# A change to a kernel

A Trainium2 kernel in raw Bass. Each change is traced through the code before it is run; then its result is given, and at the end why.

## The inputs

From the reference program:

~~~python
D_MODEL = 2048
BATCH = 1
SEQ = 256
DEPTH = 2
CTX_LEN = 256
GRID_W = 64
N_EVEN = (DEPTH + 1) // 2
N_ODD = DEPTH // 2
ADA_CHUNKS = 6
NORM_EPS = 1e-6
A_WIDTH = D_MODEL // 2
A_HEAD_DIM = 64
A_HEADS = A_WIDTH // (2 * A_HEAD_DIM)
ROPE_BASE = 10000.0
Q_BLOCK = 128
B_WIDTH = D_MODEL - A_WIDTH
B_HEAD_DIM = 64
B_HEADS = B_WIDTH // B_HEAD_DIM
DECAY_LORA = 64
ICLR_LORA = 64
GATE_LORA = 160
GN_EPS = 64e-5
B_COLS = 3 * B_WIDTH + 2 * DECAY_LORA + 2 * ICLR_LORA + GATE_LORA
IN_COLS = 3 * A_WIDTH + B_COLS
CONV_WIDTH = 31
CONV_CH = D_MODEL
D_FF = 4 * D_MODEL
kernel_name = 'hybrid_diffattn_rwkv7_conformer_dit'
~~~

The reference program's inputs, by name, type and shape:

~~~text
x: float32 [1, 256, 2048]
c: float32 [1, 2048]
ctx: float32 [1, 256, 2048]
c_ctx: float32 [2048]
ada_w: float32 [2, 2048, 12288]
ada_b: float32 [2, 12288]
norm1_g: float32 [2, 2048]
norm2_g: float32 [2, 2048]
mlp_w1: float32 [2, 2048, 8192]
mlp_w2: float32 [2, 8192, 2048]
mix_in_w: float32 [1, 2048, 6560]
mix_out_w: float32 [1, 2048, 2048]
q_norm_g: float32 [1, 64]
k_norm_g: float32 [1, 64]
lambda_q1: float32 [1, 64]
lambda_k1: float32 [1, 64]
lambda_q2: float32 [1, 64]
lambda_k2: float32 [1, 64]
subln_g: float32 [1, 128]
shift_mu: float32 [1, 3488]
decay_w0: float32 [1, 2, 1024]
decay_up: float32 [1, 2, 64, 1024]
iclr_a0: float32 [1, 2, 1024]
iclr_up: float32 [1, 2, 64, 1024]
gate_up: float32 [1, 160, 1024]
k_k: float32 [1, 1024]
k_a: float32 [1, 1024]
r_k: float32 [1, 16, 64]
gn_w: float32 [1, 1024]
gn_b: float32 [1, 1024]
conv_pw1_w: float32 [1, 2048, 4096]
conv_pw1_b: float32 [1, 4096]
conv_dw_w: float32 [1, 31, 2048]
conv_dw_b: float32 [1, 2048]
conv_ln_g: float32 [1, 2048]
conv_ln_b: float32 [1, 2048]
conv_pw2_w: float32 [1, 2048, 2048]
conv_pw2_b: float32 [1, 2048]
~~~

## The kernel

This version passes the check below. Parts that the changes do not touch are left out, as marked.

~~~python
from contextlib import ExitStack
import itertools
import numpy as np
import concourse.bass as bass
from concourse import mybir
ALU = mybir.AluOpType
ACT = mybir.ActivationFunctionType
F32 = mybir.dt.float32
F32R = mybir.dt.float32r
AX_X = mybir.AxisListType.X
P = 128
D = 2048
KT = D // P
SEQ = 256
TOK = 512
# ... lines 16 to 20 left out
HEADS = 8
HD = 64
# ... lines 23 to 28 left out
TAPS = 31
# ... lines 30 to 73 left out
class Steps:
    def __init__(self, eng, sem):
        self.eng, self.sem, self.base, self.n = eng, sem, 0, 0
    def inc(self, ins):
        ins.then_inc(self.sem, 1)
        self.n += 1
    def wait(self):
        self.eng.wait_ge(self.sem, self.base + self.n)
    def link(self, ins):
        self.inc(ins)
        self.wait()
# ... lines 85 to 96 left out
(C_MR, C_MK, C_MV, C_A0, C_A1, C_KK, C_KA, C_RK, C_GW, C_GB) = range(10)
C_HR, C_OR, C_OKA = 10, 13, 16
# ... lines 99 to 109 left out
class Pass:
    def __init__(self, reg, off):
        self.reg, self.off = reg, off
    def n(self, per, c=0):
        return self.reg * per + (self.off * per + c)
    def ds(self, n, first=0):
        return bass.ds(self.reg * n + (self.off * n + first), n)
    def next(self):
        return Pass(self.reg, self.off + 1)
    def last(self):
        return Pass(self.reg, self.off - 1)
# ... lines 121 to 128 left out
        sb("blk", P, P)
        sb("table", P, HEADS, C_N)
        sb("cur", P, C_N)
# ... lines 132 to 144 left out
        sb("t12", P, 2, TOK)
        sb("a", P, 2, TOK)
        sb("kd", P, 2, TOK)
        sb("lw", P, 2, 4, P)
# ... lines 149 to 190 left out
def build_trunk(nc, a, out):
    with ExitStack() as top:
        def sb(stack, name, shape, dt=F32):
            return stack.enter_context(nc.sbuf_tensor(name, shape, dt))
        def sem(name):
            return top.enter_context(nc.semaphore(name))
# ... lines 197 to 199 left out
        ps = top.enter_context(nc.psum_tensor("ps", [P, 8, NB], F32))
# ... lines 201 to 207 left out
        part = line[:, 2:4, :]
# ... lines 209 to 211 left out
        ident = sb(top, "ident_t", [P, P])
# ... lines 213 to 222 left out
        epsc = sb(top, "epsc", [P, 2])
# ... lines 224 to 253 left out
        rw, at = rwkv_memory(nc)
# ... lines 255 to 288 left out
        dve_s, act_s = sem("dve_steps"), sem("act_steps")
# ... lines 290 to 298 left out
        def send(sp, src, n, before, between=None):
# ... lines 300 to 349 left out
        def pe_product(pe, m, groups, before_chunk=None, bank_free=None):
            for c in range(NCH):
# ... lines 352 to 355 left out
                for g, (stationary, wc, x_hi, x_lo, dst, opens) in enumerate(groups):
                    if c == 0 and bank_free:
                        bank_free(g)
                    for kk in range(CHUNK):
                        k = c * CHUNK + kk
                        first, last = k == 0, k == KT - 1
# ... lines 362 to 387 left out
        def pe_transposes(pe, n0, src, tiles):
            per = NB // (tiles * P)
            for i in range(KT // per):
# ... lines 391 to 393 left out
                for j in range(per):
                    for t in range(tiles):
                        k = i * per + j
                        o = (j * tiles + t) * P
                        tr = pe.transpose(ps[:, n % 4, o:o + P], src[:, t, k * P:(k + 1) * P], ident[:, :])
                tr.then_inc(tr_ps, 1)
        def pe_first_turns(pe, k0, k1):
            for k in range(k0, k1):
                if k >= 4:
                    pe.wait_ge(xt_ok, k - 3)
                for t in range(4):
                    tr = pe.transpose(ps[:, k % 4, t * P:(t + 1) * P], xn4[:, t, k * P:(k + 1) * P], ident[:, :])
                tr.then_inc(tr_ps, 1)
# ... lines 407 to 410 left out
        def dve_first_columns(dve, steps, p):
            dve.wait_ge(col_ps, 2 * p + 2)
            for st in range(2):
                for o in (4 * p, 16 + 4 * p):
                    ins = nc.vector.tensor_tensor(mcol[:, 32 * st + o:32 * st + o + 4], ps[:, 6, COLS + 32 * st + o:COLS + 32 * st + o + 4],
# ... lines 416 to 419 left out
            steps.wait()
# ... lines 421 to 424 left out
            steps.wait()
# ... lines 426 to 466 left out
        def act_deviation(act, steps, q):
            squares_at[q] = steps.base + steps.n
            act.wait_ge(norm_sum, q)
            nc.scalar.activation(small[:, 4:6], small[:, 0:2], ACT.Sqrt, scale=1.0 / D, bias=epsc[:, 0:1]).then_inc(norm_std, 1)
# ... lines 471 to 506 left out
        def act_stats(act, q, x, xn, tiles):
# ... lines 508 to 511 left out
            nc.scalar.activation(small[:, 4:4 + tiles], small[:, 0:tiles], ACT.Sqrt, scale=1.0 / D,
                                 bias=epsc[:, 0:1]).then_inc(norm_std, 1)
# ... lines 514 to 532 left out
        def gate_bias(pool, l, c):
            pool.dma_start(gate[:, :], a["ada_b"][l:l + 1, c * D:(c + 1) * D].to_broadcast([P, D])).then_inc(gate_in, 16)
        def gate_part(pool, n, l, c, g):
# ... lines 536 to 538 left out
            pool.dma_start(gate[:, :], mod_d[l, g:g + 1, c * D:(c + 1) * D].to_broadcast([P, D]), accum_op=ALU.add).then_inc(gate_in, 16)
# ... lines 540 to 596 left out
        def piece_step(dve, n):
            b, k = divmod(n, KT)
            acc, scale = macc[b % 3], s32[:, k, 0:1]
            dve.wait_ge(piece_in[n % M_BUF], 16 * (n // M_BUF + 1))
            if k == 0:
                if b >= 3:
                    dve.wait_ge(mrow_ps, b - 2)
                nc.vector.tensor_scalar(acc, piece[n % M_BUF], scale, None, ALU.mult).then_inc(macc_ok, 1)
# ... lines 605 to 650 left out
        def turn_root(act, n):
# ... lines 652 to 654 left out
            nc.scalar.activation(turn_std, turn_ss, ACT.Sqrt, scale=1.0 / HD, bias=epsc[:, 0:1]).then_inc(at_std, 1)
# ... lines 656 to 660 left out
        def turn_rows(dve, steps, n):
# ... lines 662 to 681 left out
            steps.wait()
            steps.link(nc.vector.tensor_tensor(groups, groups, over(cos), ALU.mult))
            nc.vector.tensor_tensor(rows, rows, turn[:, :, :], ALU.add).then_inc(at_rp, 1)
        def turn_tables(dve, steps):
            dve.wait_ge(at_cst, 16 * 9)
            halves = lambda t, h: t.rearrange("p t (x h d) -> p t x h d", h=2, d=HD // 4)[:, :, :, h, :]
            for cos, sin, gain in ((cos_q, sin_q, gain_q), (cos_k, sin_k, gain_k)):
# ... lines 689 to 693 left out
                steps.wait()
        def lambda_sums(dve, steps):
# ... lines 696 to 699 left out
            steps.wait()
# ... lines 701 to 710 left out
        rws = {n: sem("rw_" + n) for n in (
            "cst", "cst2", "lora", "init", "in", "gin", "k", "sq", "nrm_ps", "nrm", "a_ps", "a", "z_ps", "lw",
            "cum_ps", "cum", "v", "prod", "tr_ps", "tr", "sc_ps", "sc", "mb", "mt_d", "mbt_ps", "mt_a", "z_lev", "zz", "off_ps", "off_a", "off_d", "th", "th1",
            "rh_ps", "rh", "u_ps", "u", "o_ps", "o", "st_ps", "sp", "epi_ps", "om", "sqo", "pr",
            "g_ps", "y", "bv", "khd")}
# ... lines 716 to 722 stand in the diff
            return rw["scl"] if b else rw["scc"]
        TRB = [3, 6, 0, 1, 3]
# ... lines 725 to 730 stand in the diff
        LAT = [False, False, True, True]
        def bc(x, n):
            return x.rearrange("p d (o t) -> p d o t", o=1).to_broadcast([P, x.shape[1], n, x.shape[2]])
# ... lines 734 to 740 left out
        def rwkv_pool(pool, first):
            R = rw["rkv"]
            def load_inputs(x):
# ... lines 744 to 749 left out
                pool.dma_start(R[:, 0, 1, 1:SEQ + 1], rwkv_d[x.ds(P), SEQ:TOK]).then_inc(rws["in"], 16)
# ... lines 751 to 769 left out
        def act_lora_loads(act):
            for j, r0 in enumerate((WL0, AL0)):
                act.dma_start(lora_in[:, j, :, 1:SEQ + 1], rwkv_d[r0:r0 + P, :].rearrange("p (s t) -> p s t", s=2)).then_inc(rws["lora"], 16)
            act.dma_start(gate_rows[:, 0, 1:SEQ + 1], rwkv_d[GL0:GL0 + P, SEQ:TOK]).then_inc(rws["lora"], 16)
            act.dma_start(gate_rows[0:32, 1, 1:SEQ + 1], rwkv_d[GL0 + P:GL0 + GATE, SEQ:TOK]).then_inc(rws["lora"], 16)
        def act_lora_squash(act):
            W = rws
            act.wait_ge(W["init"], 1)
            nc.scalar.activation(rw["th"][:, 0, :], rw["t12"][:, 0, :], ACT.Tanh).then_inc(W["cst2"], 1)
# ... lines 779 to 781 left out
            nc.scalar.activation(rw["sg"][:, 0, :], rw["t12"][:, 1, 0:SEQ], ACT.Sigmoid).then_inc(W["cst2"], 1)
            nc.scalar.activation(rw["sg"][0:32, 1, :], rw["t12"][0:32, 1, SEQ:TOK], ACT.Sigmoid).then_inc(W["cst2"], 1)
# ... lines 784 to 791 left out
                    src = src.rearrange("p (l d n) -> p l d n", l=LEVELS, d=2)
                act.dma_start(dst, src).then_inc(rws["cst"], 16)
        def rwkv_act(act, steps, attention):
# ... lines 795 to 801 stand in the diff
                    nc.scalar.activation(rw["a"][:, d, :], ps[:, prep_bank(x, d), :], ACT.Sigmoid,
                                         bias=rw["cur"][:, C_A0 + d:C_A0 + d + 1]).then_inc(W["a"], 1)
            def decays(x):
                for d in range(2):
# ... lines 806 to 813 stand in the diff
                    act.wait_ge(W["cum_ps"], x.n(4, n + 1))
                    src = ps[:, prep_bank(x, 5 + n), 0:2 * (P + 1)].rearrange("p (t s) -> p t s", t=2)
                    nc.scalar.activation(rw["ep"][:, d, 2 * pr:2 * pr + 2, :], src, ACT.Exp, scale=-C_DECAY)
                    nc.scalar.activation(rw["en"][:, d, 2 * pr:2 * pr + 2, :], src, ACT.Exp, scale=C_DECAY).then_inc(W["cum"], 1)
            def turned(x):
                for n, dst in enumerate([rw["vt"][:, :, :], rw["kht"][:, 0, :, :], rw["bht"][:, 0, :, :],
                                         rw["kht"][:, 1, :, :], rw["bht"][:, 1, :, :]]):
# ... lines 821 to 831 stand in the diff
                    h = own_half(e)
                    ins = nc.scalar.activation(rw["zz"][h, b, :, :].rearrange("p (i c) s -> p i c s", c=2),
                                               pair_scores(b)[h, :, :, h].rearrange("p c i s -> p i c s"), ACT.Copy)
                ins.then_inc(W["zz"], 1)
            def corners(x, h):
                act.wait_ge(W["off_ps"], x.n(8, h + 1))
                nc.scalar.activation(rw["nt"][:, h, :, :], ps[:, NTB[h], 0:4 * HB].rearrange("p (c s) -> p c s", c=4), ACT.Copy,
                                     scale=-1.0).then_inc(W["off_a"], 1)
# ... lines 840 to 853 left out
            def corner_out(x, b):
                act.wait_ge(W["off_ps"], x.n(8, 6 + 2 * b))
# ... lines 856 to 862 stand in the diff
                    level_values(x, k)
                    if k >= NT_DVE - 2:
# ... lines 865 to 869 left out
            def scan(x, last):
                for c in range(4):
# ... lines 872 to 884 left out
                    elif c == 2:
                        if not last:
                            exponentials(x.next(), (0, 1))
                    else:
                        if not last:
                            exponentials(x.next(), (2, 3))
# ... lines 891 to 899 stand in the diff
                scan(x, last)
            p0 = Pass(0, 0)
            def norm_and_exponentials():
                key_norm(p0)
                exponentials(p0, range(4))
            attention(lambda: rates(p0), lambda: decays(p0), norm_and_exponentials)
# ... lines 906 to 913 left out
        def dve_tables(dve, steps):
            W, V = rws, nc.vector
            R, T, cur = rw["rkv"], rw["table"], rw["cur"]
# ... lines 917 to 921 left out
            steps.wait()
# ... lines 923 to 930 left out
            steps.wait()
# ... lines 932 to 936 left out
            steps.wait()
        def dve_lora(dve, steps, part):
            W, V = rws, nc.vector
            R, T, cur = rw["rkv"], rw["table"], rw["cur"]
# ... lines 941 to 946 left out
            if part == 0:
                dve.wait_ge(W["lora"], 64)
                shift(two(rw["t12"][:, 0, :]), lora_in[:, 0, :, :], two(kd0), cur[:, 0:1], cur[:, 4:5]).then_inc(W["init"], 1)
                dve.wait_ge(W["init"], 1)
            elif part == 1:
                steps.inc(shift(two(rw["al"][:, :]), lora_in[:, 1, :, :], two(kd0), cur[:, 1:2], cur[:, 5:6]))
                steps.wait()
            elif part == 2:
                steps.inc(shift(rw["t12"][:, 1, 0:SEQ], gate_rows[:, 0, :], kd0[:, 0:SEQ], cur[:, 2:3], cur[:, 6:7]))
                steps.wait()
            else:
                shift(rw["t12"][0:32, 1, SEQ:TOK], gate_rows[0:32, 1, :], kd0[0:32, 0:SEQ], cur[0:32, 3:4], cur[0:32, 7:8]).then_inc(W["init"], 1)
# ... lines 959 to 963 left out
        def rwkv_dve(dve, steps, attention):
            W = rws
            V = nc.vector
            R, T, cur = rw["rkv"], rw["table"], rw["cur"]
            two = lambda x: x.rearrange("p (s t) -> p s t", s=2)
            kd0 = rw["kd"][:, 0, :]
            t12 = rw["t12"]
# ... lines 971 to 979 left out
            def shift_half(dst, n):
                steps.wait()
                steps.inc(V.tensor_scalar(dst, dst, cur[:, C_HR + n:C_HR + n + 1], None, ALU.mult))
            def shift_mix(dst, src, tmp, n):
                steps.wait()
# ... lines 985 to 1003 left out
            def shift_value(x, part):
                if part == 0:
                    steps.wait()
                    shift_sum(two(kd1), R[:, 2, :, :])
                elif part == 1:
# ... lines 1009 to 1031 stand in the diff
                dve.wait_ge(W["cum"], x.n(4, 2 * d + 2))
                en = rw["en"][:, d, :, IN[d]:IN[d] + P]
                steps.inc(V.tensor_tensor(rw["kh"][:, d, :, :], four(rw["kd"][:, d, :]), en, ALU.mult))
                steps.wait()
                V.tensor_tensor(rw["bh"][:, d, :, :], four(rw["a"][:, d, :]), en, ALU.mult).then_inc(W["khd"], 1)
            def scaled_queries(x):
                for d in range(2):
                    ep = rw["ep"][:, d, :, :]
                    steps.inc(V.tensor_tensor(rw["kx"][:, d, :, 0, :], four(rw["kk"][:, :]), ep[:, :, EX[d]:EX[d] + P], ALU.mult))
                    if d == 1:
                        steps.wait()
                    ins = V.tensor_tensor(rw["kx"][:, d, 2:4, 1, :], two(rw["r"][:, :]), ep[:, 2:4, IN[d]:IN[d] + P], ALU.mult)
                    if d == 0:
                        steps.inc(ins)
                ins.then_inc(W["prod"], 1)
            def chunk_decays(x):
                for c in range(3):
                    for d in range(2):
                        ins = V.tensor_tensor(rw["pm"][:, d, c, 0:1], rw["ep"][:, d, SCAN[d][c], EN[d]:EN[d] + 1],
                                              rw["en"][:, d, SCAN[d][c + 1], ST[d]:ST[d] + 1], ALU.mult)
                        steps.inc(ins)
            def mask_scores(x, c):
                for inst in range(4):
# ... lines 1055 to 1057 left out
                    if LAT[c]:
                        ins = V.tensor_tensor(rw["scl"][:, c - 2, inst, :].rearrange("p (q t) -> p q t", q=4),
                                              ps[:, SCB[n], :].rearrange("p (q t) -> p q t", q=4), m, ALU.mult)
                    else:
                        ins = V.tensor_tensor(rw["scc"][:, c, inst, :].rearrange("p (q t) -> p q t", q=2),
# ... lines 1063 to 1077 left out
            def own_blocks(x, b):
                dve.wait_ge(W["z_lev"], x.n(NS, NS - 1 + b))
                h = own_half(1)
                V.tensor_copy(rw["tt"][h, 2 * b:2 * b + 2, :, h].rearrange("p c i s -> p i c s"),
                              ps[h, ZB[b], :].rearrange("p (i c s) -> p i c s", c=2, s=HB)).then_inc(W["off_d"], 1)
            def turned_blocks(x, b):
                dve.wait_ge(W["off_ps"], x.n(8, 4 + 3 * b))
                V.tensor_copy(rw["zt"][:, b, :, :], ps[:, MB[b], 0:4 * HB].rearrange("p (j s) -> p j s", s=HB)).then_inc(W["off_d"], 1)
            def corner_out(x, b):
                dve.wait_ge(W["off_ps"], x.n(8, 6 + 2 * b))
# ... lines 1088 to 1103 stand in the diff
            def with_bonus(x):
                steps.wait()
                dve.wait_ge(W["bv"], x.n(1, 1))
                steps.inc(V.tensor_tensor(t12[:, 0, 0:SEQ], t12[:, 0, 0:SEQ], rw["bv"][:, :], ALU.add))
            def gated(x):
                steps.wait()
                dve.wait_ge(W["g_ps"], x.n(1, 2))
                V.tensor_tensor(yT[:, x.ds(1, HEADS), :], t12[:, 0:1, 0:SEQ], ps[:, EPI:EPI + 1, 0:SEQ], ALU.mult).then_inc(W["y"], 1)
            def bonus_sum(x):
                steps.inc(V.tensor_copy(rw["gn"][:, :], cur[:, C_GW:C_GB + 1]))
                steps.inc(V.tensor_tensor(t12[:, 1, 0:SEQ], rw["kd"][:, 0, SEQ:TOK], rw["kd"][:, 1, SEQ:TOK], ALU.add))
            def bonus_product(x):
                steps.wait()
# ... lines 1117 to 1143 stand in the diff
                    elif k == 7:
                        bonus_product(x)
                    elif k == 8:
                        chunk_decays(x)
                    elif k == 9:
# ... lines 1149 to 1167 left out
            def scan(x, last):
                for c in range(4):
                    dve.wait_ge(W["u_ps"], x.n(4, c + 1))
                    V.tensor_tensor(rw["u"][:, :, :], ps[:, 6, 0:4 * HD].rearrange("p (t s) -> p t s", t=4), rw["rh"][:, :, :],
# ... lines 1172 to 1179 stand in the diff
                    if c:
                        steps.link(V.tensor_tensor(new, src, old, ALU.add))
                        src = new
# ... lines 1183 to 1187 left out
                        corner_out(x, 1)
                    if c == 0 and not last:
                        dve.wait_ge(W["bv"], x.n(1, 1))
# ... lines 1191 to 1200 stand in the diff
            def outputs(x):
                dve.wait_ge(W["o_ps"], x.n(2, 2))
                steps.link(V.tensor_tensor(rw["o"][:, P:SEQ], ps[:, 2, 0:P], rw["o"][:, P:SEQ], ALU.add))
                V.tensor_tensor(rw["o"][:, 0:P], ps[:, 2, P:SEQ], rw["o"][:, 0:P], ALU.add).then_inc(W["o"], 1)
            def body(x, first, last):
# ... lines 1206 to 1217 stand in the diff
                    current(p0)
# ... lines 1219 to 1228 stand in the diff
            scaled_keys(p0, 0)
            scaled_keys(p0, 1)
            scaled_queries(p0)
            body(p0, True, False)
            for i in range(1, HEADS - 1):
# ... lines 1234 to 1241 stand in the diff
            gated(p7)
        def rwkv_pe(pe, attention):
            W = rws
            R = rw
            half = lambda h: slice(h * HD, (h + 1) * HD)
            def rates(x, bank_free):
                pe.wait_ge(W["in"], x.n(96, 96))
                bank_free()
                for d in range(2):
                    pe.matmul(ps[:, prep_bank(x, d), :], R["aup"][half(d), :], R["al"][half(d), :], start=True, stop=True).then_inc(W["a_ps"], 1)
            def decays(x, d):
                pe.wait_ge(W["a"], x.n(2, d + 1))
                for t in range(4):
                    mm = pe.matmul(ps[:, prep_bank(x, 2 + d), t * P:(t + 1) * P], R["th"][0:HD + 1, d, t * P:(t + 1) * P], R["wup"][0:HD + 1, d, :],
                                   start=True, stop=True)
# ... lines 1257 to 1264 stand in the diff
                if n == 1:
                    pe.wait_ge(W["nrm"], x.n(1, 1))
                if n >= 2:
                    pe.wait_ge(W["cum"], x.n(4, n - 1))
# ... lines 1269 to 1272 left out
            def turn(x, n):
# ... lines 1274 to 1277 left out
                if n == 4:
                    pe.wait_ge(W["tr"], x.n(5, 1))
                d, src = (n - 1) // 2, R["kh"] if n % 2 else R["bh"]
                for t in range(4):
                    tile = R["v"][:, t * P:(t + 1) * P] if n == 0 else src[:, d, t, :]
                    tr = pe.transpose(ps[:, TRB[n], t * P:(t + 1) * P], tile, ident[:, :])
                tr.then_inc(W["tr_ps"], 1)
            def scores(x, c, first):
                if c == 0:
                    pe.wait_ge(W["prod"], x.n(1, 1))
                    pe.wait_ge(W["tr"], x.n(5, 3))
                if c == 1:
                    pe.wait_ge(W["tr"], x.n(5, 5))
# ... lines 1291 to 1299 left out
            def free_of_scores(x, b):
                pe.wait_ge(W["sc"], x.n(16, max(m for m in range(16) if SCB[m] == b) + 1))
# ... lines 1302 to 1342 left out
            def corner_half(x, b):
                pe.wait_ge(W["zz"], x.n(NS + 2, NS + 1 + b))
                pe.wait_ge(W["off_d"], x.n(6, 1 + b))
# ... lines 1346 to 1363 left out
            def corner(x, b):
                pe.wait_ge(W["off_a"], x.n(6, 3 + b))
                pe.wait_ge(W["off_d"], x.n(6, 3 + 2 * b))
# ... lines 1367 to 1374 left out
            def mean(x):
                pe.wait_ge(W["o"], x.n(2, 2))
# ... lines 1377 to 1383 stand in the diff
                pe.matmul(ps[:, EPI, 0:SEQ], R["gup"][:, 0, :], R["sg"][:, 0, :], start=True, stop=False)
                pe.matmul(ps[:, EPI, 0:SEQ], R["gup"][0:32, 1, :], R["sg"][0:32, 1, :], start=False, stop=True).then_inc(W["g_ps"], 1)
            def bonus(x):
                pe.wait_ge(W["pr"], x.n(1, 1))
                pe.wait_ge(W["y"], x.n(1, 1))
# ... lines 1389 to 1401 stand in the diff
                for k in range(1, NS):
                    if k >= NT_DVE:
                        turn_last(x, k - NT_DVE)
                    if k < NT_DVE:
                        update(x, k)
                    if k in (2, 3):
# ... lines 1408 to 1413 stand in the diff
                update(x, NS - 1)
                corner_half(x, 0)
# ... lines 1416 to 1423 left out
            def outputs_of(c):
# ... lines 1425 to 1432 left out
                mm.then_inc(W["o_ps"], 1)
            def scan(x, last):
# ... lines 1435 to 1437 left out
                for c in range(4):
# ... lines 1439 to 1448 left out
                    if c == 0 and not last:
                        rates(x.next(), bonus_read)
                    elif c == 1:
                        if not last:
                            decays(x.next(), 1)
# ... lines 1454 to 1459 stand in the diff
                    if c % 2 == 0:
                        pe.wait_ge(W["off_a"], x.n(6, 5 + c // 2))
                        pe.wait_ge(W["off_d"], x.n(6, 4 + c))
# ... lines 1463 to 1479 left out
                            pe.wait_ge(W["o"], x.n(2, 1))
                        outputs_of(c)
# ... lines 1482 to 1491 stand in the diff
                if not last:
                    for n in range(5):
                        turn(x.next(), n)
            def body(x, first, last):
                inverse(x, first)
                scan(x, last)
            p0, p7 = Pass(0, 0), Pass(0, HEADS - 1)
            def first_rates():
# ... lines 1500 to 1503 left out
                rates(p0, lambda: pe.wait_ge(at_e, 4 * HEADS))
            def first_decays():
                decays(p0, 0)
                decays(p0, 1)
            def first_norm():
                key_norm(p0)
                decay_sums(p0, 0)
# ... lines 1511 to 1516 stand in the diff
            body(p0, True, False)
            for i in range(1, HEADS - 1):
                body(Pass(0, i), False, False)
            body(p7, False, True)
# ... lines 1521 to 1526 stand in the diff
        M_MLP1 = M_PW2 + 4
        B_OFF = Q_ALL
# ... lines 1529 to 1563 left out
        def late_step(dve, n):
            b, k = divmod(n, KT)
            acc, scale = lacc[:, b % 2, :], cvec[:, 3, k:k + 1]
            dve.wait_ge(late_in[n % L_BUF], 16 * (n // L_BUF + 1))
            if k == 0:
                if b >= 2:
                    dve.wait_ge(mrow_ps, ADA_M + b - 1)
                nc.vector.tensor_scalar(acc, lpiece[n % L_BUF], scale, None, ALU.mult).then_inc(macc_ok, 1)
# ... lines 1572 to 1645 left out
        def act_rest(act, steps):
# ... lines 1647 to 1683 left out
            for n in range(8):
# ... lines 1685 to 1689 left out
                for j in range(4):
                    src = ps[:, 4 + 2 * (n % 2) + j // 2, (j % 2) * SEQ:(j % 2 + 1) * SEQ]
                    bias = col_of("pw1b", (n % 2) * KT + 4 * b + j)
# ... lines 1693 to 1708 left out
            nc.scalar.activation(tmpa[:, 0, 0:SEQ], ps[:, 7, 0:SEQ], ACT.Sqrt, scale=1.0 / D, bias=epsc[:, 0:1]).then_inc(cstd_ok, 1)
# ... lines 1710 to 1723 left out
        def dve_rest(dve, steps):
            V = nc.vector
            stage_end(dve, 3)
            def modulation_columns():
# ... lines 1728 to 1730 left out
                steps.wait()
# ... lines 1732 to 1734 left out
                steps.wait()
# ... lines 1736 to 1809 left out
            def tap(f, t):
# ... lines 1811 to 1813 left out
                else:
                    dve.wait_ge(steps.sem, done[f])
                    ins = V.scalar_tensor_tensor(out=cu[:, f, :], in0=x, scalar=wt, in1=cu[:, f, :], op0=ALU.mult, op1=ALU.add)
                steps.inc(ins)
                done[f] = steps.base + steps.n
            def convolved():
                steps.wait()
# ... lines 1821 to 2066 left out
        def _(act):
# ... lines 2068 to 2114 left out
            A = at
# ... lines 2116 to 2124 left out
            def exponentials(i, ns):
                for n in ns:
# ... lines 2127 to 2129 left out
                    nc.scalar.activation(A["e"][:, n, :], ps[:, SC_BANKS[n], :], ACT.Exp, scale=HD ** -0.5,
                                         bias=A["st"][:, 28 + n:29 + n], accum_out=A["st"][:, 32 + n:33 + n]).then_inc(at_e, 1)
# ... lines 2132 to 2147 left out
            def attention(first_rates, first_decays, first_exponentials):
                keys(0)
                for n in range(HEADS + 1):
                    if n < HEADS:
                        exponentials(n, (0, 1, 2))
                    if n:
                        first_turned(n - 1)
                    if n == HEADS:
                        first_decays()
                    if n < HEADS:
                        exponentials(n, (3,))
                    if n:
                        squares(n - 1)
                    if n + 1 < HEADS:
                        keys(n + 1)
                    if n:
                        root(n - 1)
                    if n == 5:
                        act_lora_squash(act)
                    elif n == 3:
                        act_constant_loads(act)
                    if n == HEADS:
                        first_exponentials()
                    if n < HEADS:
                        act_ada(act, 0, (n + Q_AT) * NB, n + Q_AT, 0, n * 16, 0)
                    if n == HEADS - 1:
                        first_rates()
# ... lines 2175 to 2177 left out
        def _(dve):
# ... lines 2179 to 2238 left out
            A = at
# ... lines 2240 to 2282 left out
            def attention(first_rows, first_keys, first_unit_keys):
                queries(0)
                for n in range(HEADS + 1):
                    if n < HEADS:
                        maxima(n)
                    if n >= 2:
                        rows_out(n - 2)
                    if n:
                        second_turned(n - 1)
                    if n == HEADS:
                        first_keys()
                    if n < HEADS:
                        first_map(n)
                        second_map(n)
                    if n + 1 < HEADS:
                        queries(n + 1)
                    if n:
                        outputs(n - 1)
                    if 1 <= n <= 4:
                        dve_lora(dve, steps, n - 1)
                    elif 5 <= n <= 7:
                        first_rows(n)
                    if n == 6:
                        dve_lora_ones(dve)
                rows_out(HEADS - 1)
                first_unit_keys()
# ... lines 2309 to 2311 left out
        def _(pe):
# ... lines 2313 to 2315 left out
            for q in range(ADA_A):
                for c in range(NCH):
                    pe_ada_chunk(pe, q, q, c, q % 2, q - 1 if q >= 2 else None)
                if q == 1:
# ... lines 2320 to 2325 left out
                    for k in range(KT):
                        tr = pe.transpose(ps[:, 7, k * TAPS:(k + 1) * TAPS], dwr[:, k * P:(k + 1) * P], ident[0:TAPS, 0:TAPS])
# ... lines 2328 to 2359 left out
            A = at
            def turned(i):
# ... lines 2362 to 2371 left out
                for t in range(4):
                    tr = pe.transpose(ps[:, 0, t * P:(t + 1) * P], k[:, t, :], ident[:, :])
                tr.then_inc(at_tp, 1)
                for t in range(2):
                    tr = pe.transpose(ps[:, 1, t * P:(t + 1) * P], q[:, t, :], ident[:, :])
# ... lines 2377 to 2387 left out
            def maps_turned(i):
                for t in range(2):
                    pe.wait_ge(at_p, i * 2 + (t + 1))
                    for k in range(4):
                        tr = pe.transpose(ps[:, k // 2, (k % 2) * SEQ + t * P:(k % 2) * SEQ + (t + 1) * P],
# ... lines 2393 to 2405 left out
            def outputs_turned(i):
                pe.wait_ge(at_on, i + 1)
                for t in range(2):
                    tr = pe.transpose(ps[:, 5, SEQ + t * P:SEQ + (t + 1) * P], A["on"][:, t, :], ident[:, :])
                tr.then_inc(at_ot, 1)
            def attention(first_rates, first_decays, first_norm):
                turned(0)
                for n in range(HEADS + 1):
                    if n < HEADS:
                        scores(n)
                    if n >= 2:
                        outputs_turned(n - 2)
                    if n < HEADS:
                        weights(n, 0)
                        weights(n, 1)
                    if n:
                        maps_turned(n - 1)
                    if n < HEADS:
                        weights(n, 2)
                    if n == HEADS:
                        first_decays()
                    if n:
                        values(n - 1)
                    if n + 1 < HEADS:
                        turned(n + 1)
                    if n < HEADS:
                        weights(n, 3)
                    if n == HEADS - 1:
                        first_rates()
                first_norm()
                outputs_turned(HEADS - 1)
# ... lines 2437 to 2455 left out
~~~

## The check

Each version is built for the chip and then run in the instruction-level simulator with its race detector on. The run must end, and the outputs must be finite and agree with the reference within bounds. A version can fail by a data race, a semaphore race, a deadlock, NaN or inf, wrong values, a read of memory that it has not written, or a refusal by the build. The simulator fills memory that was never written with NaN and refuses most reads of bytes that still belong to an earlier tile. The race detector takes semaphore waits and drains, with what follows from them, as order. Queue order serves between TensorE's matmuls and transposes, except in the row-tile case below; on another engine it does not order a compute instruction's write after an earlier compute instruction's read, whatever the distance. It also counts as data races, when nothing orders them, two engines on one PSUM bank and 32-partition quadrant, reads included; two matmuls from different row tiles of one tiling mode into one bank and quadrant; and two Pool instructions in which different Q7 cores both read or both write the same 16 partitions, the cores being counted from each operand's start partition. A wait on an engine's compute instruction covers its earlier compute instructions. Most reads of SBUF or PSUM bytes last written under another tensor's name are refused, padding included.

## Change 1, to the kernel above

~~~diff
--- before.py
+++ after.py
@@ -716,7 +716,7 @@
         ZB, MB, GB, NTB = [0, 3], [7, 4], [6, 2], [4, 7]
         NT_DVE = 2 * (LEVELS - 1)
         NS = 2 * LEVELS
-        SCB = [7, 2, 6, 0, 1, 3, 4, 7, 2, 6, 1, 3, 4, 7, 2, 6]
+        SCB = [7, 4, 6, 0, 1, 3, 2, 7, 4, 6, 1, 3, 2, 7, 4, 6]
         late_half = lambda d: slice((1 - d) * HB, (2 - d) * HB)
         own_half = lambda d: slice(d * HB, (d + 1) * HB)
         def pair_scores(b):
@@ -725,6 +725,10 @@
         EPI = 5
         PREP = [5, 7, 5, 7, 5, 7, 5, 7, 5]
         FIRST_PREP = [2, 7, 2, 7, 2, 7, 2, 7, 2]
+        def norm_bank(x):
+            return 2 if x.off == 0 else 4
+        def norm_back_bank(x):
+            return 7 if x.off == 0 else 4
         def prep_bank(x, n):
             return (FIRST_PREP if x.off == 0 else PREP)[n]
         RHB = [0, 1]
@@ -795,7 +799,7 @@
             W = rws
             four = lambda b: ps[:, b, :].rearrange("p (t s) -> p t s", t=4)
             def rates(x):
-                act.wait_ge(W["k"], x.n(1, 1))
+                act.wait_ge(W["k"], x.n(2, 1))
                 nc.scalar.activation(rw["t12"][:, 0, :], rw["k"][:, :], ACT.Square, scale=rw["cur"][:, C_KK:C_KK + 1]).then_inc(W["sq"], 1)
                 for d in range(2):
                     act.wait_ge(W["a_ps"], x.n(2, d + 3))
@@ -806,8 +810,8 @@
                     act.wait_ge(W["z_ps"], x.n(2, d + 3))
                     nc.scalar.activation(rw["lw"][:, d, :, :], four(prep_bank(x, 2 + d)), ACT.Sigmoid).then_inc(W["lw"], 1)
             def key_norm(x):
-                act.wait_ge(W["nrm_ps"], x.n(1, 1))
-                nc.scalar.activation(rw["t12"][:, 1, :], ps[:, prep_bank(x, 4), :], ACT.Sqrt).then_inc(W["nrm"], 1)
+                act.wait_ge(W["nrm_ps"], x.n(2, 1))
+                nc.scalar.activation(rw["t12"][:, 1, 0:8], ps[:, norm_bank(x), 0:8], ACT.Sqrt).then_inc(W["nrm"], 1)
             def exponentials(x, ns):
                 for n in ns:
                     d, pr = n // 2, n % 2
@@ -821,11 +825,11 @@
                     act.wait_ge(W["tr_ps"], x.n(5, n + 1))
                     nc.scalar.activation(dst, four(TRB[n]), ACT.Copy, scale=-1.0 if n in (2, 4) else 1.0).then_inc(W["tr"], 1)
             def deviation_squares(x):
-                act.wait_ge(W["om"], x.n(1, 1))
+                act.wait_ge(W["om"], x.n(2, 1))
                 nc.scalar.activation(rw["t12"][:, 0, 0:SEQ], rw["o"][:, :], ACT.Square).then_inc(W["sqo"], 1)
             def deviation(x):
-                act.wait_ge(W["epi_ps"], x.n(3, 3))
-                nc.scalar.activation(rw["t12"][:, 0, SEQ:TOK], ps[:, EPI, SEQ:TOK], ACT.Sqrt, scale=1.0 / HD, bias=epsc[:, 1:2]).then_inc(W["sqo"], 1)
+                act.wait_ge(W["epi_ps"], x.n(4, 3))
+                nc.scalar.activation(rw["t12"][:, 0, SEQ:SEQ + 4], ps[:, EPI, SEQ:SEQ + 4], ACT.Sqrt, scale=1.0 / HD, bias=epsc[:, 1:2]).then_inc(W["sqo"], 1)
             def packed(x, b):
                 act.wait_ge(W["sc"], x.n(16, 8 * b + 8))
                 for e in range(2):
@@ -856,7 +860,6 @@
                 nc.scalar.activation(rw["tt"][own_half(1), 2 * b:2 * b + 2, 2:4, late_half(1)].rearrange("p c i s -> p i c s"),
                                      ps[own_half(1), GB[b], 0:4 * HB].rearrange("p (i c s) -> p i c s", c=2, s=HB), ACT.Copy).then_inc(W["off_a"], 1)
             def inverse(x):
-                packed(x, 1)
                 corners(x, 0)
                 corners(x, 1)
                 for k in range(NT_DVE):
@@ -891,9 +894,10 @@
                 if not last:
                     turned(x.next())
             def body(x, first, last):
+                packed(x, 0)
                 if not first:
                     deviation_squares(x.last())
-                packed(x, 0)
+                packed(x, 1)
                 if not first:
                     deviation(x.last())
                 inverse(x)
@@ -1009,23 +1013,27 @@
                     shift_half(two(kd1), 2)
                 else:
                     shift_mix(two(rw["v"][:, :]), R[:, 2, :, :], two(kd1), 2).then_inc(W["v"], 1)
-            def decayed_keys(x):
-                dve.wait_ge(W["k"], x.n(1, 1))
+            def decayed_keys(x, part):
+                dve.wait_ge(W["k"], x.n(2, 1))
                 dve.wait_ge(W["v"], x.n(1, 2))
                 dve.wait_ge(W["a"], x.n(2, 2))
-                steps.link(V.tensor_scalar(rw["kd"][:, :, :], rw["a"][:, :, :], cur[:, C_KA:C_KA + 1], cur[:, C_OKA:C_OKA + 1], ALU.mult, ALU.add))
+                if part == 0:
+                    steps.inc(V.tensor_scalar(rw["kd"][:, :, :], rw["a"][:, :, :], cur[:, C_KA:C_KA + 1], cur[:, C_OKA:C_OKA + 1], ALU.mult, ALU.add))
+                    return
+                steps.wait()
                 kb = rw["k"][:, :].rearrange("p (o t) -> p o t", o=1).to_broadcast([P, 2, TOK])
                 steps.inc(V.tensor_tensor(rw["kd"][:, :, :], rw["kd"][:, :, :], kb, ALU.mult))
-            def key_scale(x, h):
-                if h == 0:
-                    dve.wait_ge(W["nrm"], x.n(1, 1))
-                    steps.link(V.tensor_scalar(t12[:, 1, :], t12[:, 1, :], 1e-12, None, ALU.max))
-                o = slice(h * SEQ, (h + 1) * SEQ)
-                steps.inc(V.reciprocal(t12[:, 0, o], t12[:, 1, o]))
+            def key_scale(x):
+                dve.wait_ge(W["nrm"], x.n(1, 1))
+                steps.link(V.tensor_scalar(t12[:, 1, 0:8], t12[:, 1, 0:8], 1e-12, None, ALU.max))
+                steps.link(V.reciprocal(t12[:, 1, 8:16], t12[:, 1, 0:8]))
+                V.tensor_copy(t12[:, 0, :].rearrange("p (j s) -> p j s", s=HD),
+                              t12[:, 1, 8:16].rearrange("p (j o) -> p j o", o=1).to_broadcast([P, 8, HD])).then_inc(W["k"], 1)
             def unit_keys(x):
                 steps.wait()
+                dve.wait_ge(W["nrm_ps"], x.n(2, 2))
                 steps.link(V.scalar_tensor_tensor(out=rw["kk"][:, :], in0=rw["k"][:, :], scalar=cur[:, C_KK:C_KK + 1],
-                                                  in1=t12[:, 0, :], op0=ALU.mult, op1=ALU.mult))
+                                                  in1=ps[:, norm_back_bank(x), :], op0=ALU.mult, op1=ALU.mult))
                 kkb = rw["kk"][:, :].rearrange("p (o t) -> p o t", o=1).to_broadcast([P, 2, TOK])
                 steps.link(V.tensor_tensor(rw["a"][:, :, :], rw["a"][:, :, :], kkb, ALU.mult))
             def scaled_keys(x, d):
@@ -1088,16 +1096,19 @@
                 V.tensor_copy(rw["tt"][own_half(0), 2 * b:2 * b + 2, 0:2, late_half(0)].rearrange("p c i s -> p i c s"),
                               ps[own_half(0), GB[b], 0:4 * HB].rearrange("p (i c s) -> p i c s", c=2, s=HB)).then_inc(W["off_d"], 1)
             def centred(x):
-                dve.wait_ge(W["epi_ps"], x.n(3, 2))
+                dve.wait_ge(W["epi_ps"], x.n(4, 2))
                 dve.wait_ge(W["o"], x.n(2, 2))
                 V.scalar_tensor_tensor(out=rw["o"][:, :], in0=ps[:, EPI, 0:SEQ], scalar=-1.0 / HD, in1=rw["o"][:, :],
                                        op0=ALU.mult, op1=ALU.add).then_inc(W["om"], 1)
-            def group_scale(x, h):
+            def group_scale(x):
                 dve.wait_ge(W["sqo"], x.n(2, 2))
-                steps.inc(V.reciprocal(t12[:, 1, h * P:(h + 1) * P], t12[:, 0, SEQ + h * P:SEQ + (h + 1) * P]))
+                steps.link(V.reciprocal(t12[:, 0, SEQ + 4:SEQ + 8], t12[:, 0, SEQ:SEQ + 4]))
+                V.tensor_copy(t12[:, 1, 0:SEQ].rearrange("p (j s) -> p j s", s=HD),
+                              t12[:, 0, SEQ + 4:SEQ + 8].rearrange("p (j o) -> p j o", o=1).to_broadcast([P, 4, HD])).then_inc(W["om"], 1)
             def normalised(x):
                 steps.wait()
-                steps.inc(V.tensor_tensor(t12[:, 0, 0:SEQ], rw["o"][:, :], t12[:, 1, 0:SEQ], ALU.mult))
+                dve.wait_ge(W["epi_ps"], x.n(4, 4))
+                steps.inc(V.tensor_tensor(t12[:, 0, 0:SEQ], rw["o"][:, :], ps[:, EPI, SEQ:TOK], ALU.mult))
             def affine(x):
                 steps.wait()
                 steps.inc(V.tensor_scalar(t12[:, 0, 0:SEQ], t12[:, 0, 0:SEQ], rw["gn"][:, 0:1], rw["gn"][:, 1:2], ALU.mult, ALU.add))
@@ -1117,27 +1128,26 @@
                 V.scalar_tensor_tensor(out=t12[:, 1, 0:SEQ], in0=t12[:, 1, 0:SEQ], scalar=cur[:, C_RK:C_RK + 1],
                                        in1=rw["r"][:, :], op0=ALU.mult, op1=ALU.mult).then_inc(W["pr"], 1)
             def bonus_values(x):
-                dve.wait_ge(W["epi_ps"], x.n(3, 1))
+                dve.wait_ge(W["epi_ps"], x.n(4, 1))
                 V.tensor_tensor(rw["bv"][:, :], ps[:, EPI, SEQ:TOK], rw["v"][:, SEQ:TOK], ALU.mult).then_inc(W["bv"], 1)
             def inverse(x, first, last):
                 for c in range(3):
                     mask_scores(x, c)
-                    if c == 0 and not first:
+                    if c == 1 and not first:
                         centred(x.last())
                 mask_scores(x, 3)
                 for k in range(NS):
                     masked(x, k)
                     if not first:
                         if k == 1:
-                            group_scale(x.last(), 0)
-                            group_scale(x.last(), 1)
-                        elif k == 2:
+                            group_scale(x.last())
+                        elif k == 3:
                             normalised(x.last())
-                        elif k == 3:
+                        elif k == 4:
                             affine(x.last())
-                        elif k == 4:
+                        elif k == 5:
                             with_bonus(x.last())
-                        elif k == 5:
+                        elif k == 6:
                             gated(x.last())
                     if k == 6:
                         bonus_sum(x)
@@ -1172,8 +1182,6 @@
                                     ALU.add).then_inc(W["u"], 1)
                     if c == 3:
                         break
-                    if c == 2 and not last:
-                        key_scale(x.next(), 0)
                     dve.wait_ge(W["st_ps"], x.n(3, c + 1))
                     src = ps[:, 3, 0:2 * HD].rearrange("p (d s) -> p d s", d=2)
                     new, old = sp[:, c % 2, :, :], sp[:, 1 - c % 2, :, :]
@@ -1191,10 +1199,12 @@
                         for part in range(3):
                             shift_value(x.next(), part)
                     if c == 1 and not last:
-                        decayed_keys(x.next())
+                        key_scale(x.next())
+                        decayed_keys(x.next(), 0)
                     if c == 2:
                         if not last:
-                            key_scale(x.next(), 1)
+                            decayed_keys(x.next(), 1)
+                            unit_keys(x.next())
                         dve.wait_ge(W["o_ps"], x.n(2, 1))
                         V.tensor_copy(rw["o"][:, :], ps[:, 2, 0:SEQ]).then_inc(W["o"], 1)
                         dve.wait_ge(W["o"], x.n(2, 1))
@@ -1206,12 +1216,11 @@
                 inverse(x, first, last)
                 scan(x, last)
                 if not last:
-                    unit_keys(x.next())
                     scaled_keys(x.next(), 0)
                     scaled_keys(x.next(), 1)
+                    dve.wait_ge(W["o_ps"], x.n(2, 2))
+                    scaled_queries(x.next())
                 outputs(x)
-                if not last:
-                    scaled_queries(x.next())
             p0, p7 = Pass(0, 0), Pass(0, HEADS - 1)
             def first_rows(n):
                 if n == 5:
@@ -1219,10 +1228,12 @@
                 for part in range(3):
                     (shift_key, shift_query, shift_value)[n - 5](p0, part)
             def first_unit_keys():
-                key_scale(p0, 0)
-                key_scale(p0, 1)
-                unit_keys(p0)
-            attention(first_rows, lambda: decayed_keys(p0), first_unit_keys)
+                key_scale(p0)
+            def first_keys():
+                decayed_keys(p0, 0)
+                decayed_keys(p0, 1)
+            attention(first_rows, first_keys, first_unit_keys)
+            unit_keys(p0)
             stage_end(dve, 2)
             dve.wait_ge(W["cst"], 64)
             steps.link(V.memset(rw["tt"][:, :, :, :], 0.0))
@@ -1234,8 +1245,7 @@
                 body(Pass(0, i), False, False)
             body(p7, False, True)
             centred(p7)
-            group_scale(p7, 0)
-            group_scale(p7, 1)
+            group_scale(p7)
             normalised(p7)
             affine(p7)
             with_bonus(p7)
@@ -1257,8 +1267,20 @@
                 mm.then_inc(W["z_ps"], 1)
             def key_norm(x):
                 pe.wait_ge(W["sq"], x.n(1, 1))
-                pe.wait_ge(W["lw"], x.n(2, 1))
-                pe.matmul(ps[:, prep_bank(x, 4), :], R["blk"][:, :], R["t12"][:, 0, :], start=True, stop=True).then_inc(W["nrm_ps"], 1)
+                if x.off == 0:
+                    pe.wait_ge(W["lw"], x.n(2, 1))
+                else:
+                    pe.wait_ge(W["off_d"], x.last().n(6, 5))
+                for t in range(4):
+                    mm = pe.matmul(ps[:, norm_bank(x), 2 * t:2 * t + 2], R["t12"][:, 0, t * P:(t + 1) * P], R["blk"][:, 0:P:HD], start=True, stop=True)
+                mm.then_inc(W["nrm_ps"], 1)
+            def key_back(x):
+                if x.off == 0:
+                    pe.wait_ge(W["cum"], x.n(4, 3))
+                pe.wait_ge(W["k"], x.n(2, 2))
+                for t in range(4):
+                    tr = pe.transpose(ps[:, norm_back_bank(x), t * P:(t + 1) * P], R["t12"][:, 0, t * P:(t + 1) * P], ident[:, :])
+                tr.then_inc(W["nrm_ps"], 1)
             def decay_sums(x, n):
                 d, pr = n // 2, n % 2
                 pe.wait_ge(W["lw"], x.n(2, 2))
@@ -1377,7 +1399,14 @@
                 pe.matmul(ps[:, EPI, 0:SEQ], R["blk"][:, :], R["o"][:, :], start=True, stop=True).then_inc(W["epi_ps"], 1)
             def variance(x):
                 pe.wait_ge(W["sqo"], x.n(2, 1))
-                pe.matmul(ps[:, EPI, SEQ:TOK], R["blk"][:, :], R["t12"][:, 0, 0:SEQ], start=True, stop=True).then_inc(W["epi_ps"], 1)
+                for t in range(2):
+                    mm = pe.matmul(ps[:, EPI, SEQ + 2 * t:SEQ + 2 * t + 2], R["t12"][:, 0, t * P:(t + 1) * P], R["blk"][:, 0:P:HD], start=True, stop=True)
+                mm.then_inc(W["epi_ps"], 1)
+            def scale_back(x):
+                pe.wait_ge(W["om"], x.n(2, 2))
+                for t in range(2):
+                    tr = pe.transpose(ps[:, EPI, SEQ + t * P:SEQ + (t + 1) * P], R["t12"][:, 1, t * P:(t + 1) * P], ident[:, :])
+                tr.then_inc(W["epi_ps"], 1)
             def gates(x):
                 pe.wait_ge(W["gin"], x.n(32, 32))
                 pe.wait_ge(W["sqo"], x.n(2, 2))
@@ -1389,13 +1418,13 @@
                 pe.matmul(ps[:, EPI, SEQ:TOK], R["blk"][:, :], R["t12"][:, 1, 0:SEQ], start=True, stop=True).then_inc(W["epi_ps"], 1)
             def inverse(x, first):
                 for c in range(4):
-                    if c == 0 and not first:
+                    if c == 1 and not first:
                         mean(x.last())
                     scores(x, c, first)
-                    if c == 2 and not first:
-                        variance(x.last())
                 opened(x, 0)
                 update(x, 0)
+                if not first:
+                    variance(x.last())
                 corners(x, 0)
                 corners(x, 1)
                 opened(x, 1)
@@ -1408,6 +1437,8 @@
                         opened_corner(x, k - 2)
                     if k == 1 and not first:
                         gates(x.last())
+                    elif k == 2 and not first:
+                        scale_back(x.last())
                     elif k == 8:
                         bonus(x)
                 update(x, NS - 2)
@@ -1454,6 +1485,7 @@
                     elif c == 2:
                         if not last:
                             decay_sums(x.next(), 0)
+                            key_back(x.next())
                     elif c == 3 and not last:
                         decay_sums(x.next(), 3)
                     pe.wait_ge(W["rh"], x.n(4, c + 1))
@@ -1482,10 +1514,8 @@
                     if c == 0:
                         corner(x, 1)
                         if not last:
+                            key_norm(x.next())
                             decays(x.next(), 0)
-                    elif c == 1:
-                        if not last:
-                            key_norm(x.next())
                     elif c == 2:
                         if not last:
                             decay_sums(x.next(), 2)
@@ -1511,6 +1541,7 @@
             attention(first_rates, first_decays, first_norm)
             for n in range(1, 4):
                 decay_sums(p0, n)
+            key_back(p0)
             stage_end(pe, 2)
             for n in range(5):
                 turn(p0, n)
@@ -1521,6 +1552,7 @@
             mean(p7)
             variance(p7)
             gates(p7)
+            scale_back(p7)
         M_OUT, M_MLP0 = MIX_M, MIX_M + 4
         M_PW1 = M_MLP0 + 32
         M_PW2 = M_PW1 + 8
~~~

### Trace

**1. The hunks in order.**
- `SCB` exchanges PSUM banks 2 and 4 at indices 1, 6, 8, 12 and 14.
- `norm_bank` gives 2 for pass 0 and 4 otherwise. `norm_back_bank` gives 7 or 4.
- ACT: `k`, `nrm_ps` and `om` become two per pass, `epi_ps` four. The roots shrink to 8 and 4 columns. `packed(x, 1)` moves before `deviation`.
- DVE: `decayed_keys` splits into parts. `key_scale` and `group_scale` work on narrow columns and then broadcast into `t12`. `unit_keys` and `normalised` read PSUM.
- DVE order: `centred` moves to c=1, the epilogue steps move to k=1, 3, 4, 5, 6, `key_scale` goes to scan c=1, `unit_keys` to c=2, and `scaled_queries` before `outputs`.
- PE: `key_norm` and `variance` give token-major sums. `key_back` and `scale_back` are new transposes. `mean` moves to c=1, `variance` after `update(x, 0)`, `key_norm` to the end of scan c=0, and `key_back` to c=2.

**2. Is the new arithmetic the same?** `key_norm` takes `t12[:, 0, t*P:(t+1)*P]` (128 channels by 128 tokens) as the stationary operand and `blk[:, 0:P:HD]`, columns 0 and 64, as the moving one. The Trainium skill's tensor engine page gives lhsT.T @ rhs, so the output is 128 tokens by 2 heads at columns 2t, 2t+1. Four tiles fill 0:8. `key_scale` spreads column j over `t12[:, 0, 64j:64j+64]`. Block t then holds columns 2t and 2t+1, the pass's 2 heads for token tile t, which is token by channel, and the transpose restores channel by token. With SEQ=256, `variance` fills 256:260 of bank 5, the root lands in `t12[:, 0, 256:260]`, the reciprocal in 260:264, and `scale_back` writes 256:512. Every shape matches. The fill of `blk` is not printed, but its use in `mean` with scale -1/HD fits ones in 64 by 64 blocks.

**3. Operand rules.** `unit_keys` has one tensor input in PSUM, with `k` in SBUF. `normalised` has `o` in SBUF and one PSUM input. Both are within the one-PSUM-tensor limit, and each matmul output stays inside one bank. The transposes read SBUF tiles with `ident`, as for `v`. Nothing here is illegal.

**4. Semaphore counts.** `k`: pass 0 gives 1 (`shift_key`) and 2 (`key_scale`), pass 1 gives 3 and 4. `rates(p1)` waits n(2,1)=3 and `key_back(p1)` waits 4. `nrm_ps`: `key_norm(p1)` is 3, `key_back(p1)` is 4, and `unit_keys(p1)` waits 4. `om`: `centred(p0)` 1, `group_scale(p0)` 2, `centred(p1)` 3. `epi_ps`: `bonus(p0)` 1, then mean, variance and scale_back of p0 are 2, 3, 4, and `bonus(p1)` is 5 = n(4,1). At the end p7 has 29 for bonus and 30, 31, 32 in the tail. Each semaphore has one incrementing engine. Any wait on them in omitted lines cannot be checked.

**5. Bank 2 against late `outputs`.** DVE now issues `scaled_queries` (`prod`) before `outputs`, which reads bank 2. Can scores overwrite it? Scores c=0 uses 7, 4, 6, 0. Bank 2 first appears at index 6, in c=1, and before c=1 PE runs `mean(x.last())` with `pe.wait_ge(W["o"], x.n(2, 2))`. That increment is the second read of `outputs`. The bank exchange and the move of `mean` close this together.

**6. Bank 4 in the scan.** `MB[1]` is 4, read by `turned_blocks(x, 1)`. By the waits, `off_d` runs own 1, 2; turned 3; corner 4; turned 5; corner 6. `key_norm(p1)` waits `x.last().n(6, 5)` = 5, exactly that read. ACT reads 4 in `key_norm`. `key_back` then waits `k`=4, which follows `nrm`, so ACT is finished. DVE reads 4 after `nrm_ps`=4. The next pass's score index 1 waits `prod`, issued after `unit_keys`. The printed scan banks otherwise are 0, 1, 2, 3, 6 and prep banks 5, 7. No conflict appears.

**7. Pass 0.** `key_norm(p0)` keeps bank 2 and the `lw` wait. `decay_sums` n=0..3 use FIRST_PREP[5..8] = 7, 2, 7, 2. `key_back(p0)` writes 7 after `cum`=3, which is ACT's read of n=2. `unit_keys(p0)` stands after attention and waits `nrm_ps`=2. PE reaches `key_back` before `stage_end(pe, 2)`, and DVE reaches `unit_keys` before `stage_end(dve, 2)`, so the stage barrier is not entered early by one side.

**8. Prep bank 5 without the old norm.** `decay_sums(x, 1)` writes bank 5, previously occupied by z for d=0, and waits `lw` n(2,2). That covers ACT's read.

**9. Hazards on `t12`.** `key_scale` overwrites plane 0 after `nrm`, hence after PE read the squares. `key_back` reads plane 0. ACT's `deviation_squares` overwrites it after `om` from `centred`, which follows DVE's `nrm_ps` wait in `unit_keys`. `group_scale` writes `t12[:, 1, 0:SEQ]` after `sqo` 2, and the earlier `bonus` matmul was awaited by `bonus_values`. `scale_back` reads it until `epi_ps` 4, which `normalised` waits before `bonus_sum` at k=6 rewrites it. Read-after-write inside both helpers uses `steps.link`, so the warning that DRAIN does not protect such a read is answered.

**10. Bank 5 in the epilogue.** `variance` waits `sqo` 1, after `centred` read columns 0:256. `gates` waits `sqo` 2, after ACT's root read. `scale_back` waits `om` 2. DVE next reads the bank after `epi_ps` 4, with `gates` already complete as an earlier PE instruction. `bonus` waits `y`, which `gated` raises. The start flags clear bits, not data, and no accumulation is open across them.

**11. Cycle through `variance`?** ACT waits in `deviation` for `variance`, which stands behind `update(x, 0)`. ACT has already issued both `packed` calls. In the passing order `update(x, 0)` precedes PE `corners(x, 0)`, on which ACT's `corners(x, 0)` waits, so `update(x, 0)` cannot need ACT work from `corners` on, and likely it does not need `deviation` either. `packed(x, 1)` waits `sc` 16. DVE's `centred` sits after mask c=1 and needs only `mean`, already issued before scores c=1. `scale_back` at PE k=2 needs `group_scale` at DVE k=1, while DVE waits for it only at k=3. No cycle follows.

**12. Cycle through `key_back`?** PE at c=2 waits `key_scale`, which DVE issues at c=1 after `st_ps` 2. That needs ACT's `key_norm`, whose call lies in omitted lines; the printed c=2 and c=3 branches hold only exponentials, so it lies earlier. `decays(x.next(), 1)` is issued at PE c=1, so its inputs exist. DVE's `unit_keys` waits on `key_back`, which stands before PE's `rh` 3 wait. By then DVE has passed `st_ps` 3, which seems to put PE beyond `key_back` already, so that wait is free.

**13. Moved writes.** `unit_keys` multiplies `a` at c=2, after decayed part 0 consumed raw `a` at c=1, with `steps.wait()` between. `scaled_queries` rewrites `kx` while PE's scan may read it; the new `dve.wait_ge(W["o_ps"], x.n(2, 2))` stands before it and covers PE's earlier reads.

**14. Weighing.** No printed line yields a fault. The riskiest new access is `key_norm` and `key_back` on bank 4 in the scan, closed by the `off_d` 5 wait and by `prod` before the next scores. The residual risk is omitted waits on `k`, `om` or `sc` that might still carry old counts, with deadlock or a race as the result. The forecast is a pass.

Verdict before the run: it passes the check (chance of passing: 82 in 100).

### Result

The version passed the check. It also gave the right result on a Trainium2 chip.

## Why change 1 passed

A near version failed with a data race:

~~~text
PsumBankConflict: PSUM bank conflict (core 0): PE WRITE(ps) and the earlier DVE READ(ps) both use PSUM bank 2, partitions 0-31, and nothing orders them: the earlier instruction is DVE instruction #811 and engine PE is only synchronized with DVE instructions through #810.
Prior Instruction I-7458 : DVE TensorTensor wait:S[rw_o_ps]>=2 out=[dt.float32@rw_o_set+128:[[256, 128], [1, 128]]] in=[dt.float32@ps_set+1024:[[4096, 128], [1, 128]], dt.float32@rw_o_set+128:[[256, 128], [1, 128]]] op=AluOpType.add  update:S[dve_steps]++1
[cut]
~~~

From that version to this one:

~~~diff
--- before.py
+++ after.py
@@ -717,5 +717,5 @@
         NT_DVE = 2 * (LEVELS - 1)
         NS = 2 * LEVELS
-        SCB = [7, 2, 6, 0, 1, 3, 4, 7, 2, 6, 1, 3, 4, 7, 2, 6]
+        SCB = [7, 4, 6, 0, 1, 3, 2, 7, 4, 6, 1, 3, 2, 7, 4, 6]
         late_half = lambda d: slice((1 - d) * HB, (2 - d) * HB)
         own_half = lambda d: slice(d * HB, (d + 1) * HB)
@@ -1419,5 +1419,5 @@
             def inverse(x, first):
                 for c in range(4):
-                    if c == 2 and not first:
+                    if c == 1 and not first:
                         mean(x.last())
                     scores(x, c, first)
~~~

The riskiest spot is PSUM bank 2 at the pass boundary. DVE now issues `scaled_queries(x.next())`, which raises `prod`, before `outputs(x)`, whose two adds still read `ps[:, 2, ...]`. The `prod` wait that opens scores c=0 therefore no longer covers those reads; in the passing kernel it did, because `outputs` came first.

Two lines restore the order. `SCB` starts `[7, 4, 6, 0]`, so c=0 avoids bank 2, which first appears at index 6, in c=1. `if c == 1 and not first: mean(x.last())` places `pe.wait_ge(W["o"], x.n(2, 2))` before that group, and this increment sits on the second add of `outputs`.

The near version had bank 2 at index 1 and `mean` at c=2. Its message names DVE #811, the add reading `ps_set+1024` under `rw_o_ps`>=2 (the first add of `outputs`), with PE synchronised only through #810. The PE write is likely score index 1, and #810 likely the last product of `scaled_queries`; the message names neither. By the printed lines, either hunk alone would leave an uncovered write, at index 6 or at index 1 (not run; the rest of `scores` is left out).

The deciding rule, from the check, the PSUM page and the message: two engines on one bank and quadrant need an order, even for a read against a write.

The trace in hindsight. The forecast was right. Step 5 decided it: it asked whether scores could overwrite bank 2 under the late `outputs`, and closed it with the bank exchange and the move of `mean` together, the two lines that separate the near version. Step 12 rested on left-out lines for ACT's `key_norm` call and on a guess, "seems to put PE beyond `key_back` already", for `st_ps` 3. Step 11 inferred what `update(x, 0)` needs from the passing order. The result settles the doubts about unseen waits on `k`, `om` and `sc`, and about deadlock through `variance` and `key_back`. Both the simulator and the chip gave the right result.

To carry over. When a producer's signal is moved ahead of PSUM reads that it used to follow, list every bank that the other engine writes after waiting on that signal, and find, for each that the late reads touch, a wait that still covers them.
